# A change to a kernel

A Trainium2 kernel in Tile. Each change is traced through the code before it is run; then its result is given, and at the end why.

## The inputs

From the reference program:

~~~python
D_MODEL = 1024
BATCH = 1
SEQ = 2048
DEPTH = 1
CHUNK = 64
N_HEADS_TOTAL = 16
HEAD_DIM = D_MODEL // N_HEADS_TOTAL
N_HEADS_A = 4
LEFT_CHUNKS = 8
BAND = (LEFT_CHUNKS + 1) * CHUNK
MAX_REL = 128
N_HEADS_B = 4
Q_BLOCK = 128
N_HEADS_C = 8
DECAY_LORA = D_MODEL // 16
AAA_LORA = D_MODEL // 16
GATE_LORA = D_MODEL // 8
WIDTH_A = N_HEADS_A * HEAD_DIM
WIDTH_B = N_HEADS_B * HEAD_DIM
WIDTH_C = N_HEADS_C * HEAD_DIM
MIX_WIDTH = WIDTH_A + WIDTH_B + WIDTH_C
COLS_A = 3 * WIDTH_A
COLS_B = 3 * WIDTH_B + N_HEADS_B
COLS_C = 3 * WIDTH_C + DECAY_LORA + AAA_LORA + GATE_LORA
IN_COLS = COLS_A + COLS_B + COLS_C
C_SPLITS = [int(s) for s in np.cumsum([WIDTH_C, WIDTH_C, WIDTH_C, DECAY_LORA, AAA_LORA])]
D_FF = ((8 * D_MODEL // 3 + 127) // 128) * 128
CONV_W = 3
RMS_EPS = 1e-6
LNX_EPS = 64e-5
NEG_INF = -1e30
kernel_name = "hybrid_chunked_fox_rwkv7_convglu"
_drawn_inputs = setup_inputs
def setup_inputs(seed: int = 0) -> dict:
    key = jax.random.key(seed)
    ks = iter(jax.random.split(key, 32))
    nrm = lambda shape, s: jax.random.normal(next(ks), shape, jnp.float32) * s
    L = DEPTH
    return {
        "x": jax.random.normal(next(ks), (BATCH, SEQ, D_MODEL), jnp.float32),
        "mix_norm_g": 1.0 + nrm((L, D_MODEL), 0.02),
        "w_in": nrm((L, D_MODEL, IN_COLS), D_MODEL ** -0.5),
        "q_norm_a": 1.0 + nrm((L, HEAD_DIM), 0.02),
        "k_norm_a": 1.0 + nrm((L, HEAD_DIM), 0.02),
        "rel_bias": nrm((L, N_HEADS_A, 2 * MAX_REL + 1), 0.5),
        "q_norm_b": 1.0 + nrm((L, HEAD_DIM), 0.02),
        "k_norm_b": 1.0 + nrm((L, HEAD_DIM), 0.02),
        "forget_bias": 3.0 + nrm((L, N_HEADS_B), 0.5),
        "shift_mu": jax.random.uniform(next(ks), (L, COLS_C), jnp.float32),
        "w0": -2.0 + nrm((L, WIDTH_C), 0.5),
        "w2": nrm((L, DECAY_LORA, WIDTH_C), 0.5 * DECAY_LORA ** -0.5),
        "a0": nrm((L, WIDTH_C), 0.1),
        "a2": nrm((L, AAA_LORA, WIDTH_C), AAA_LORA ** -0.5),
        "g2": nrm((L, GATE_LORA, WIDTH_C), GATE_LORA ** -0.5),
        "k_k": 0.85 + nrm((L, N_HEADS_C, HEAD_DIM), 0.05),
        "k_a": 1.0 + nrm((L, N_HEADS_C, HEAD_DIM), 0.05),
        "r_k": nrm((L, N_HEADS_C, HEAD_DIM), 0.1),
        "lnx_g": 1.0 + nrm((L, WIDTH_C), 0.02),
        "lnx_b": nrm((L, WIDTH_C), 0.02),
        "w_out": nrm((L, MIX_WIDTH, D_MODEL), MIX_WIDTH ** -0.5),
        "ffn_norm_g": 1.0 + nrm((L, D_MODEL), 0.02),
        "w_up": nrm((L, D_MODEL, 2 * D_FF), D_MODEL ** -0.5),
        "conv_w": nrm((L, CONV_W, D_FF), CONV_W ** -0.5),
        "conv_b": nrm((L, D_FF), 0.02),
        "w_down": nrm((L, D_FF, D_MODEL), D_FF ** -0.5),
    }
def setup_inputs(seed=0):
    import zlib
    import numpy as np
    out = dict(_drawn_inputs(seed))
    spreads = {}
    factors = {'mix_norm_g': 3.333,
     'q_norm_a': 8.0,
     'k_norm_a': 8.0,
     'rel_bias': 3.243,
     'q_norm_b': 8.0,
     'k_norm_b': 8.0,
     'w2': 2.832,
     'a0': 3.545,
     'k_k': 7.831,
     'lnx_g': 8.0,
     'lnx_b': 7.6,
     'ffn_norm_g': 3.843,
     'conv_b': 5.876}
    for name, (base, spread) in spreads.items():
        noise = np.random.default_rng([zlib.crc32(name.encode()), seed]).standard_normal(out[name].shape)
        drawn = base * np.exp(spread * noise) if base else spread * noise
        out[name] = __import__('jax').numpy.asarray(drawn.astype(out[name].dtype))
    for name, factor in factors.items():
        out[name] = (out[name] * factor).astype(out[name].dtype)
    return out
~~~

## The kernel

This version passes the check below. Parts that the changes do not touch are left out, as marked.

~~~python
import collections
import functools
import itertools
import math
from contextlib import ExitStack
import concourse.bass as bass
import concourse.tile as tile
from concourse import mybir
from concourse._compat import with_exitstack
F32 = mybir.dt.float32
F32R = mybir.dt.float32r
BF16 = mybir.dt.bfloat16
AF = mybir.ActivationFunctionType
ALU = mybir.AluOpType
AX = mybir.AxisListType
PSUM = bass.MemoryType.PSUM
DRAM = bass.MemoryType.DRAM
P = 128
SEQ = 2048
DM = 1024
KT = DM // P
TB = 512
V = lambda nc: nc.vector
G_ = lambda nc: nc.gpsimd
LEV = {'acc': G_, 'w': G_, 'kka': V, 'kf': V, 'rk': V, 'n': V, 'l': V}
NEED = (8, 8, 8, 8, 8, 8, 8, 32)
AHEAD = 3
XG = 4
BUFS = {"fr": 8, "bk": 8, "bp": 4, "fl": 5, "wraw": 3, "wspl": 2, "xt": 4, "pr": 6, "st": 4, "raw": 3, "yh": 5, "xr": 3, "tmp": 5, "wu": 3, "s4": 4, "hid": 4, "x4": 4, "vv": 1}
PACE = 1
BL = ((0, 344), (688, 340), (1368, 340))
HN = 344
OUT = (1024, 2048)
NB = SEQ // TB
DFF = 2816
NF = DFF // P
CHUNK = 64
LN_EPS = 64e-5
RMS_EPS = 1e-6
DECAY = math.exp(-0.5)
NEG = -1e30
CB = 1540
PP = {}
_n = 0
for _name, _w in (
    ("mix_g", 8), ("ffn_g", 8), ("mu", 14), ("w0", 4), ("a0", 4), ("k_k", 4), ("k_a", 4),
    ("r_k", 4), ("lnx_g", 4), ("lnx_b", 4), ("qk_g", 4), ("rel0", 4), ("conv_w", 66), ("conv_b", 22),
    ("fb", 1),
):
    PP[_name] = (_n, _n + _w)
    _n += _w
NPP = _n
CC = {}
_n = 0
for _name, _w in (("ident", 128), ("ones", 128), ("blk", 128), ("ident2", 64), ("m12", 256)):
    CC[_name] = (_n, _n + _w)
    _n += _w
NCC = _n
EXT = 767
EXTT = 383
@with_exitstack
def trunk_kernel(ctx: ExitStack, tc: tile.TileContext, xT, w_in, pp, cst, cau, rel, relr, w2, a2, g2, w_out, w_up, w_down, out, dbg=None):
    nc = tc.nc
    dbg = dbg or {}
    mm = nc.tensor.matmul
    def f(ap):
        return ap.bitcast(F32)
    nc.scalar.preload_act_table_set("natural_log_exp_and_others")
    const = ctx.enter_context(tc.tile_pool(name="const", bufs=1))
    dram = ctx.enter_context(tc.tile_pool(name="dram", bufs=1, space=DRAM))
    pps = const.tile([P, NPP], F32, name="pps")
    csts = const.tile([P, 256], F32, name="csts")
    def par(name, i=0):
        a = PP[name][0] + i
        return pps[:, a : a + 1]
    def cn(name):
        a, b = CC[name]
        return csts[:, a:b] if b <= 256 else cst1[:, a - 256 : b - 256]
    ident = cn("ident")
    eps = const.tile([P, 4], F32, name="eps")
# ... lines 81 to 85 left out
    qkD = dram.tile([8, 2, P, SEQ], F32, name="qkD")
    vD = dram.tile([2, SEQ, 256], F32, name="vD")
    ckD = dram.tile([4, 2, SEQ], F32, name="ckD")
    yD = dram.tile([DM, SEQ], F32, name="yD")
    x2D = dram.tile([DM, SEQ], F32, name="x2D")
    extD = dram.tile([4, P, EXT], F32, name="extD")
    exttD = dram.tile([4, P, EXTT], F32, name="exttD")
    def split(hi, lo, src, hi_eng=None, lo_eng=None):
        (hi_eng or nc.scalar).copy(hi, src) if (hi_eng or nc.scalar) is nc.scalar else hi_eng.tensor_copy(out=hi, in_=src)
        (lo_eng or nc.vector).tensor_tensor(lo, src, f(hi), op=ALU.subtract)
    p1 = ExitStack()
    hTp = p1.enter_context(tc.tile_pool(name="hTp", bufs=1))
    xtp = p1.enter_context(tc.tile_pool(name="xtp", bufs=1))
    ws = p1.enter_context(tc.tile_pool(name="ws", bufs=1))
    wl = p1.enter_context(tc.tile_pool(name="wl", bufs=1))
    flp = p1.enter_context(tc.tile_pool(name="flp", bufs=BUFS["fl"]))
    sp = p1.enter_context(tc.tile_pool(name="sp", bufs=4))
    t2k = p1.enter_context(tc.tile_pool(name="t2k", bufs=1))
    c1 = p1.enter_context(tc.tile_pool(name="c1", bufs=1))
    lzp = p1.enter_context(tc.tile_pool(name="lzp", bufs=2))
    qd = p1.enter_context(tc.tile_pool(name="qd", bufs=2))
    scr = p1.enter_context(tc.tile_pool(name="scr", bufs=2, space=DRAM))
    ps_f = p1.enter_context(tc.tile_pool(name="ps_f", bufs=2, space=PSUM))
    ps_mm = p1.enter_context(tc.tile_pool(name="ps_mm", bufs=3, space=PSUM))
    ps_b = p1.enter_context(tc.tile_pool(name="ps_b", bufs=2, space=PSUM))
    ps_z = p1.enter_context(tc.tile_pool(name="ps_z", bufs=1, space=PSUM))
    def t512(name, tag, dt=F32):
        return (flp if tag == "fl" else t2k).tile([P, TB], dt, name=name, tag=tag, bufs=BUFS[tag])
    x0 = [t512("x0", "fr") for kt in range(KT)]
    for kt in range(KT):
        nc.sync.dma_start(out=x0[kt], in_=xT[kt * P : (kt + 1) * P, 0:TB])
    nc.sync.dma_start(out=pps, in_=pp)
    nc.sync.dma_start(out=csts, in_=cst[:, 0:256])
    cst1 = c1.tile([P, NCC - 256], F32, name="cst1")
    nc.sync.dma_start(out=cst1, in_=cst[:, 256:NCC])
    omu = c1.tile([P, 14], F32, name="omu")
    mu0 = PP["mu"][0]
    nc.vector.tensor_scalar(omu, pps[:, mu0 : mu0 + 14], -1.0, 1.0, op0=ALU.mult, op1=ALU.add)
    nwa = c1.tile([P, 8], F32, name="nwa")
    w00 = PP["w0"][0]
    nc.vector.tensor_scalar(nwa, pps[:, w00 : w00 + 8], -1.0, None, op0=ALU.mult)
    oka = c1.tile([P, 4], F32, name="oka")
    ka0 = PP["k_a"][0]
    nc.vector.tensor_scalar(oka, pps[:, ka0 : ka0 + 4], -1.0, 1.0, op0=ALU.mult, op1=ALU.add)
    qkg = c1.tile([P, 4], F32, name="qkg")
    qg0 = PP["qk_g"][0]
# ... lines 132 to 134 left out
    carry = c1.tile([P, 14], F32, name="carry")
    nc.vector.memset(carry, 0.0)
    ccar = c1.tile([4, 1], F32, name="ccar")
    nc.vector.memset(ccar, 0.0)
    smask = c1.tile([P, TB], F32, name="smask")
# ... lines 140 to 142 left out
    wa = c1.tile([P, TB], F32, name="wa")
    gg = c1.tile([P, TB], F32, name="gg")
# ... lines 145 to 147 left out
    one32 = c1.tile([P, 8, 32], F32, name="one32")
# ... lines 149 to 151 left out
    NR = 2
    KRs, DTs, NOs = [], [], []
    for r in range(NR):
        KR = c1.tile([P, 2, 8, 64], F32, name=f"KR{r}")
        DT = c1.tile([P, 8, P], F32, name=f"DT{r}")
        nc.gpsimd.memset(DT, 0.0)
        NO = c1.tile([P, 8, P], F32, name=f"NO{r}")
        nc.gpsimd.memset(NO, 0.0)
        KRs.append(KR), DTs.append(DT), NOs.append(NO)
    Ss = []
    for i in range(4):
        S = c1.tile([P, P], F32, name=f"S{i}")
        nc.vector.memset(S, 0.0)
        Ss.append(S)
    def load_w(src, n, lo_eng=None):
        w = src.shape[-1]
        raw = wl.tile([P, n, 1040 // n], F32, name="wraw", tag="wraw", bufs=BUFS["wraw"])
        nc.sync.dma_start(out=raw[:, :, 0:w], in_=src.rearrange("(k p) c -> p k c", p=P))
        hi, lo = (ws.tile([P, n, 1040 // n], F32R, name=m, tag=m, bufs=BUFS["wspl"]) for m in ("whi", "wlo"))
        split(hi[:, :, 0:w], lo[:, :, 0:w], raw[:, :, 0:w], None, lo_eng or LEV['w'](nc))
        return hi, lo
    def project(hT, c0):
        hi, lo = load_w(w_in[:, c0 : c0 + P], KT)
        ps = ps_mm.tile([P, TB], F32, name="mm")
        for kt in range(KT):
            mm(ps, hi[:, kt, 0:P], hT[kt][:, 0, :], start=(kt == 0), stop=False)
            mm(ps, hi[:, kt, 0:P], hT[kt][:, 1, :], start=False, stop=False)
            mm(ps, lo[:, kt, 0:P], hT[kt][:, 0, :], start=False, stop=(kt == KT - 1))
            yield 3
        return ps
    def mixed(hT, j, name, m=None):
        ps = yield from project(hT, CB + j * P)
        m = m or t512(name, "fr")
        nc.scalar.activation(m, ps, AF.Identity, scale=omu[:, j : j + 1])
        mu = par("mu", j)
        nc.vector.scalar_tensor_tensor(m[:, 1:TB], ps[:, 0 : TB - 1], mu, m[:, 1:TB], op0=ALU.mult, op1=ALU.add)
        nc.vector.scalar_tensor_tensor(
            m[:, 0:1], carry[:, j : j + 1], mu, m[:, 0:1], op0=ALU.mult, op1=ALU.add
        )
        nc.vector.tensor_copy(out=carry[:, j : j + 1], in_=ps[:, TB - 1 : TB])
        return m
    def sigmoid(dst, src, bias, scale, rows=slice(0, P)):
        nc.scalar.activation(dst, src, AF.Exp, scale=scale, bias=bias)
        nc.scalar.activation(dst, dst, AF.Ln, bias=one[rows])
        nc.scalar.activation(dst, dst, AF.Exp, scale=-1.0)
    def prepare(b, xs):
        acc = t512("acc", "fl")
        def load(kt):
            if b == 0:
                return x0[kt]
            xt = xtp.tile([P, TB], F32, name="xt", bufs=BUFS["xt"])
            nc.sync.dma_start(out=xt, in_=xT[kt * P : (kt + 1) * P, b * TB : (b + 1) * TB])
            return xt
        for kt in range(KT):
            sq = t512("sq", "fl") if kt else acc
            nc.scalar.activation(sq, load(kt), AF.Square)
            if kt:
                LEV['acc'](nc).tensor_tensor(acc, acc, sq, op=ALU.add)
        yield 12
        ps = ps_mm.tile([P, TB], F32, name="mm")
        mm(ps, cn("ones"), acc, start=True, stop=True)
        rsb = xtp.tile([P, TB], F32, name="rsb")
        nc.scalar.activation(rsb, ps, AF.Ln, scale=1.0 / DM, bias=eps[:, 0:1])
        nc.scalar.activation(rsb, rsb, AF.Exp, scale=-0.5)
        def normed(kt):
            xt = load(kt)
            nc.vector.scalar_tensor_tensor(xt, xt, par("mix_g", kt), rsb, op0=ALU.mult, op1=ALU.mult)
            return xt
        n = BUFS["xt"] if b else KT
        xs.extend([normed(kt) for kt in range(n)] + [functools.partial(normed, kt) for kt in range(n, KT)])
    def block_in(xs):
        hT = []
        for kt, xt in enumerate(xs):
            xt = xt() if callable(xt) else xt
            h = hTp.tile([P, 2, TB], F32R, name=f"hT{kt}")
            split(h[:, 0, :], h[:, 1, :], xt, None, LEV['l'](nc))
            hT.append(h)
        return hT
    def lora_in(hT, res):
        lwa = yield from mixed(hT, 12, "lwa", t2k.tile([P, TB], F32, name="lwa", tag="lwa", bufs=1))
        m = lwa[0:64, :]
        sigmoid(m, m, 0.0, -2.0, slice(0, 64))
        nc.scalar.activation(m, m, AF.Identity, scale=2.0, bias=eps[0:64, 3:4])
        lg = yield from mixed(hT, 13, "lg", t2k.tile([P, TB], F32, name="lg", tag="lgs", bufs=2))
        sigmoid(lg, lg, 0.0, -1.0)
        res.update(lwa=lwa, lg=lg)
    def lora(w, lo, i, rows, pool=ps_mm, name="mm"):
        ps = pool.tile([P, TB], F32, name=name)
        mm(ps, w[rows, i * P : (i + 1) * P], lo[rows, :], start=True, stop=True)
        return ps
    def rwkv_front(b, i, hT, lo, res):
        ring = (b * 4 + i) % NR
        KR, DT, NO = KRs[ring], DTs[ring], NOs[ring]
# ... lines 245 to 247 left out
        yield 8
        cum = t512("sigw", "fr")
        sigmoid(cum, wps, nwa[:, i : i + 1], -1.0)
        L = cum
        nc.vector.tensor_tensor_scan(L, smask, cum, 0.0, op0=ALU.mult, op1=ALU.add)
        E = t2k.tile([P, 8, 65], F32, name="E", tag="E", bufs=1)
        nc.gpsimd.memset(E[:, :, 0:1], 1.0)
        nc.scalar.activation(E[:, :, 1:65], L.rearrange("p (c t) -> p c t", t=64), AF.Exp, scale=-DECAY)
        Ei = L
        nc.scalar.activation(Ei, L, AF.Exp, scale=DECAY)
        a = t512("a", "fr")
        sigmoid(a, aps, nwa[:, 4 + i : 5 + i], -1.0)
        k = yield from mixed(hT, 4 + i, "k")
        sq = t512("sq", "fr")
        nc.scalar.activation(sq, k, AF.Square, scale=par("k_k", i))
        r = yield from mixed(hT, i, "r")
        sps = ps_mm.tile([P, TB], F32, name="mm")
        mm(sps, cn("blk"), sq, start=True, stop=True)
        yield 4
        rn = t512("rn", "fr")
        nc.vector.tensor_scalar(rn, sps, 1e-24, None, op0=ALU.max)
        nc.scalar.activation(rn, rn, AF.Ln)
        nc.scalar.activation(rn, rn, AF.Exp, scale=-0.5)
        kk = rn
        nc.vector.scalar_tensor_tensor(kk, k, par("k_k", i), rn, op0=ALU.mult, op1=ALU.mult)
        kka = t512("kka", "fr")
        LEV['kka'](nc).tensor_tensor(kka, kk, a, op=ALU.mult)
        kf = a
        nc.vector.tensor_scalar(a, a, par("k_a", i), oka[:, i : i + 1], op0=ALU.mult, op1=ALU.add)
        LEV['kf'](nc).tensor_tensor(kf, a, k, op=ALU.mult)
        AK = t2k.tile([P, 4, 4, 64], F32, name="AK", tag="AK", bufs=1)
# ... lines 279 to 285 left out
        EC = sp.tile([P, 2, 8], F32, name="EC")
        nc.vector.tensor_copy(out=EC[64:128, 0, :], in_=E[0:64, :, 64])
        nc.vector.tensor_copy(out=EC[64:128, 1, :], in_=E[64:128, :, 64])
        v = t2k.tile([P, TB], F32, name="v", tag="v", bufs=2)
        yield from mixed(hT, 8 + i, "v", v)
        LZ = lzp.tile([P, 4, 2, 2, 3, 64], F32, name="LZ")
        for pp_ in range(0, 4, 2):
            for hp in range(2):
                ps = ps_f.tile([P, 2, 2, P], F32, name="rw")
                rows = slice(hp * 64, hp * 64 + 64)
                for a_ in range(2):
                    for c in range(2):
                        pr = pp_ + a_
                        mm(ps[:, a_, c, :], AK[rows, pr, 2 * c : 2 * c + 2, :], KR[rows, 0:2, pr * 2 + c, :], start=True, stop=True)
                nc.vector.tensor_tensor(
                    LZ[:, pp_ : pp_ + 2, hp, :, 0:2, :].rearrange("p a c s t -> p a c (s t)"),
# ... lines 302 to 306 left out
            ps = ps_f.tile([P, 2, 2, 2, 64], F32, name="rw")
# ... lines 308 to 317 left out
        nD = scr.tile([32, 32, 32], F32, name="nD")
# ... lines 319 to 326 left out
        NT = qd.tile([P, 32, 32], F32, name="NT", bufs=1)
        T = qd.tile([P, 8, 32], F32, name="T", bufs=1)
# ... lines 329 to 334 left out
        tm = qd.tile([P, 80], F32, name="tm", bufs=1)
# ... lines 336 to 342 left out
        iD = scr.tile([32, 32, 32], F32, name="iD")
# ... lines 344 to 350 left out
        bps = ps_mm.tile([P, TB], F32, name="mm")
# ... lines 352 to 355 left out
        bD = scr.tile([P, TB], F32, name="bD")
        nc.sync.dma_start(out=bD, in_=bv)
        res.update(b=b, i=i, lg=lg, KR=KR, DT=DT, NO=NO, LZ=LZ, v=v, bD=bD, EC=EC)
    def rwkv_back(s):
        b, i, lg, KR, DT, NO, LZ, v, bD, EC = (s[n] for n in ("b", "i", "lg", "KR", "DT", "NO", "LZ", "v", "bD", "EC"))
        S = Ss[i]
        Yt = t512("Y", "bp")
        Y = Yt.rearrange("p (a h d) -> p a h d", a=4, h=2)
        halves = (0, 2)
        UVs, Rs, Y0s, Ws, QAs = {}, {}, {}, {}, {}
        for p0 in halves:
            ps = ps_b.tile([P, 2, 2, 2, 64], F32, name="rw")
# ... lines 368 to 371 left out
            UV = UVs[p0] = t512("UV", "bk").rearrange("p (a h c d) -> p a h c d", a=2, h=2, c=2)
            nc.scalar.copy(UV[64:128, :, :, 0, :], ps[0:64, 0])
            nc.vector.tensor_copy(out=UV[0:64, :, :, 1, :], in_=ps[64:128, 0])
            R = Rs[p0] = t512("R", "bk")
            nc.scalar.copy(R.rearrange("p (u s d) -> p u s d", u=4, s=2)[:, :, 0, :], ps[:, 1].rearrange("p a h d -> p (a h) d"))
        yield NEED[0]
        for p0 in halves:
            ps = ps_b.tile([P, 4, 64], F32, name="rw")
# ... lines 380 to 392 left out
        for p0 in halves:
            ps = ps_b.tile([P, 4, P], F32, name="rw")
# ... lines 395 to 399 left out
        for p0 in halves:
            ps = ps_b.tile([P, 4, P], F32, name="rw")
# ... lines 402 to 405 left out
        for p0 in halves:
            ps = ps_b.tile([P, 4, 2, 64], F32, name="rw")
            for u in range(4):
                mm(ps[:, u].rearrange("p s d -> p (s d)"), DT[:, p0 * 2 + u, :], Rs[p0][:, u * P : (u + 1) * P], start=True, stop=True)
            W = Ws[p0] = qd.tile([P, 4, 64], F32, name="W")
# ... lines 411 to 415 left out
        for p0 in halves:
            QA = QAs[p0] = t512("QA", "bk").rearrange("p (a c n) -> p a c n", a=2, c=2)
            for c in range(2):
                ps = ps_b.tile([P, 2, P], F32, name="rw")
# ... lines 420 to 436 left out
        for p0 in halves:
            z = ps_z.tile([P, 2, 2, 2, 64], F32, name="z")
# ... lines 439 to 451 left out
        st = sp.tile([P, 8], F32, name="st")
        nc.vector.tensor_reduce(st, Y8, axis=AX.X, op=ALU.add)
        nc.vector.tensor_scalar(st, st, 1.0 / 64, None, op0=ALU.mult)
        nc.vector.tensor_tensor(Y8, Y8, st.unsqueeze(2).to_broadcast([P, 8, 64]), op=ALU.subtract)
        ysq = t512("ysq", "bp")
        nc.scalar.activation(ysq, Yt, AF.Square)
        st2 = sp.tile([P, 8], F32, name="st2")
# ... lines 459 to 463 left out
        ps = ps_b.tile([P, TB], F32, name="rw")
        for pr in range(4):
            nc.tensor.transpose(ps[:, pr * P : (pr + 1) * P], Y[:, pr].rearrange("p h d -> p (h d)"), ident)
        yl = t512("yl", "bp")
        nc.scalar.activation(yl, ps, AF.Identity, scale=par("lnx_g", i), bias=par("lnx_b", i))
# ... lines 469 to 474 left out
    def qk_in(b, hT, n):
        ts_ = slice(b * TB, (b + 1) * TB)
        ps = yield from project(hT, (0, 128, 256, 384, 768, 896, 1024, 1152)[n])
# ... lines 478 to 480 left out
        sps = ps_mm.tile([P, TB], F32, name="mm")
# ... lines 482 to 486 left out
        nc.vector.scalar_tensor_tensor(rn, ps, g, rn, op0=ALU.mult, op1=ALU.mult)
# ... lines 488 to 492 left out
    def v_in(b, hT, g):
# ... lines 494 to 497 left out
        for tt in range(4):
            ps = ps_mm.tile([P, TB], F32, name="mm")
# ... lines 500 to 506 left out
            vs = qd.tile([P, 260], F32, name="vs", bufs=2)
            nc.scalar.copy(vs[:, 0:n], ps[:, 0:n])
            nc.sync.dma_start(out=vD[g, b * TB + tt * P : b * TB + (tt + 1) * P, :], in_=vs[:, 0:256])
            if g == 1:
                lfp = ps_f.tile([P, TB], F32, name="rw")
# ... lines 512 to 516 left out
        ts_ = slice(b * TB, (b + 1) * TB)
# ... lines 518 to 529 left out
        ch = t512("ch", "fl", F32R)[0:4, :]
# ... lines 531 to 551 left out
    def weave(back, *streams):
        stream = itertools.chain(*streams)
        for need in back or ():
            while need > 0:
                w = next(stream, None)
                if w is None:
                    break
                need -= w
        for _ in stream:
            pass
    def fill(b, hT, names):
        return pipelined([v_in(b, hT, int(n[1])) if n[0] == "v" else qk_in(b, hT, int(n[1])) for n in names.split()])
    plan = ["q0 q1 v0", "q2 q3", "q4 q5 v1", "q6 q7", ""]
    last = ["", "q0", "q2", "v0", ""]
    def bias_rows():
        for n, src, dst, c0 in ((EXT, rel, extD, 512), (EXTT, relr, exttD, 0)):
            row = wl.tile([4, 1040], F32, name="row", tag="wraw", bufs=BUFS["wraw"])
            nc.sync.dma_start(out=row[:, c0 : c0 + 255], in_=src[:, 1:256])
            flat = slice(1, 512) if c0 else slice(255, EXTT)
            nc.sync.dma_start(out=row[:, n : n + 1], in_=rel[:, 0:1])
            nc.vector.tensor_copy(out=row[:, flat], in_=row[:, n : n + 1].to_broadcast([4, flat.stop - flat.start]))
            if c0:
                nc.vector.tensor_copy(out=row[:, 0:1], in_=row[:, n : n + 1])
            rowD = dram.tile([4, n], F32, name="rowD")
# ... lines 576 to 581 left out
    for b in range(NB):
        hT = block_in(xs)
        xs = []
        jobs = plan if b + 1 < NB else last
        lo = {}
        for i in range(4):
            res = {}
            weave(
                back,
                lora_in(hT, lo) if i == 0 else (),
                rwkv_front(b, i, hT, lo, res),
                prepare(b + 1, xs) if i == 2 and b + 1 < NB else (),
                fill(b, hT, jobs[i]),
            )
            back = rwkv_back(res)
            if b == 1 and i == 1:
                bias_rows()
    weave(None, fill(b, hT, "q1 q3 v1"))
# ... lines 600 to 602 left out
    c3 = p3.enter_context(tc.tile_pool(name="c3", bufs=1, side="right"))
    p2 = ExitStack()
    w3 = p2.enter_context(tc.tile_pool(name="w3", bufs=2, side="right"))
    cA = p2.enter_context(tc.tile_pool(name="cA", bufs=1))
    hd0 = p2.enter_context(tc.tile_pool(name="hd0", bufs=1))
    qp = p2.enter_context(tc.tile_pool(name="qp", bufs=1))
    sm = p2.enter_context(tc.tile_pool(name="sm", bufs=3))
    c2 = p2.enter_context(tc.tile_pool(name="c2", bufs=1))
    hd1 = p2.enter_context(tc.tile_pool(name="hd1", bufs=1))
    pt = p2.enter_context(tc.tile_pool(name="pt", bufs=BUFS["pr"]))
    ps_s = p2.enter_context(tc.tile_pool(name="ps_s", bufs=1, space=PSUM))
    ps_t = p2.enter_context(tc.tile_pool(name="ps_t", bufs=BUFS["st"], space=PSUM))
    ps_o = p2.enter_context(tc.tile_pool(name="ps_o", bufs=2, space=PSUM))
    idb = c2.tile([P, P], BF16, name="idb")
    nc.vector.tensor_copy(out=idb, in_=ident)
    caub = c2.tile([P, 2, P], BF16, name="caub")
    cauf = c2.tile([P, 2, P], F32, name="cauf")
    nc.sync.dma_start(out=cauf, in_=cau)
    nc.vector.tensor_copy(out=caub, in_=cauf)
    TS = cA.tile([P, 4, 640], F32, name="TS")
    TR = cA.tile([P, 4, 256], F32, name="TR")
    def bias(h):
        a = extD[h].rearrange("q j -> (q j)")[127 : 127 + P * (EXT - 1)]
        nc.sync.dma_start(out=TS[:, h, :], in_=a.rearrange("(q j) -> q j", q=P)[:, 0:640])
        a = exttD[h].rearrange("q j -> (q j)")[127 : 127 + P * (EXTT - 1)]
        nc.sync.dma_start(out=TR[:, h, :], in_=a.rearrange("(q j) -> q j", q=P)[:, 0:256])
        nc.gpsimd.memset(TS[0:64, h, 576:640], NEG)
        nc.gpsimd.memset(TS[64:128, h, 0:64], NEG)
        nc.gpsimd.memset(TR[64:128, h, 0:64], NEG)
    NQ = 4
    KVs, Qs = [], []
    for r, hd in enumerate((hd0, hd1)):
        K1 = hd.tile([P, SEQ], F32R, name=f"K1{r}")
        K2 = hd.tile([70, SEQ], F32R, name=f"K2{r}")
        V = hd.tile([P, 16, P], F32, name=f"V{r}")
        nc.gpsimd.memset(f(K2[64:68, :]), 1.0)
        nc.gpsimd.memset(V[:, :, 64:128], 1.0)
        KVs.append((K1, K2, V))
    for r in range(NQ):
        Q1 = qp.tile([P, TB], F32R, name=f"Q1{r}")
        Q2 = qp.tile([70, TB], F32R, name=f"Q2{r}")
        QM = qp.tile([70, TB], F32R, name=f"QM{r}")
        for q in (Q2, QM):
            nc.gpsimd.memset(f(q[64:70, :]), 1.0)
        nc.gpsimd.memset(f(QM[64:68, :]), 0.0)
        Qs.append((Q1, Q2, QM))
    def head(n, c=0, parts=1):
        g, h = divmod(n, 4)
        qt, hp = g * 4 + h // 2, h % 2
        rows = slice(hp * 64, hp * 64 + 64)
        K1, K2, V = KVs[n % 2]
        ts_ = slice(c * SEQ // parts, (c + 1) * SEQ // parts)
        js = slice(c * 16 // parts, (c + 1) * 16 // parts)
        nc.sync.dma_start(out=f(K1[0:64, ts_]), in_=qkD[qt + 2, 0, rows, ts_])
        nc.sync.dma_start(out=f(K1[64:128, ts_]), in_=qkD[qt + 2, 1, rows, ts_])
        nc.sync.dma_start(out=f(K2[0:64, ts_]), in_=qkD[qt + 2, 0, rows, ts_])
        if g == 1:
            nc.sync.dma_start(out=f(K2[68:70, ts_]), in_=ckD[h, :, ts_])
        nc.sync.dma_start(out=V[:, js, 0:64], in_=vD[g, ts_, h * 64 : h * 64 + 64].rearrange("(j p) d -> p j d", p=P))
    def queries(n, qb):
        g, h = divmod(n, 4)
        qt, hp = g * 4 + h // 2, h % 2
        rows = slice(hp * 64, hp * 64 + 64)
        tq = slice(qb * TB, (qb + 1) * TB)
        Q1, Q2, QM = Qs[(n * 4 + qb) % NQ]
        nc.sync.dma_start(out=f(Q1[0:64, :]), in_=qkD[qt, 0, rows, tq])
        nc.sync.dma_start(out=f(Q1[64:128, :]), in_=qkD[qt, 0, rows, tq])
        nc.sync.dma_start(out=f(Q2[0:64, :]), in_=qkD[qt, 1, rows, tq])
        if g == 1:
            nc.sync.dma_start(out=f(QM[0:64, :]), in_=qkD[qt, 0, rows, tq])
    def shift(n, qb):
# ... lines 674 to 676 left out
        M = sm.tile([P, 4], F32, name="M")
        for il in range(4):
# ... lines 679 to 681 left out
            if g == 0:
                j0 = max(0, i - 4)
                nk = (i + 1 - j0) * P
                ps = ps_s.tile([P, 1024], F32, name="s")
                junk = sm.tile([P, 640], BF16, name="sj", bufs=2)
                if nk <= 512:
                    nn = max(nk, 256)
                    mm(ps[:, 0:nn], Q1[0:64, qs], K1[0:64, j0 * P : j0 * P + nn], start=True, stop=True)
                    sv, tv, ja = ps[:, 0:nk], TS[:, h, 640 - nk : 640], junk[:, 0:nk]
                else:
                    for hf in range(2):
                        k0 = j0 * P + hf * 320
                        mm(ps[:, hf * 512 : hf * 512 + 320], Q1[0:64, qs], K1[0:64, k0 : k0 + 320], start=True, stop=True)
                    sv = ps.rearrange("p (a k) -> p a k", a=2)[:, :, 0:320]
                    tv = TS[:, h, :].rearrange("p (a k) -> p a k", a=2)
                    ja = junk.rearrange("p (a k) -> p a k", a=2)
                nc.vector.tensor_tensor_reduce(ja, sv, tv, 1.0, -3e38, op0=ALU.add, op1=ALU.max, accum_out=m)
                yield
            else:
                n_all = (i + 1) * P
                m2 = sm.tile([P, 2], F32, name="m2") if n_all > 1024 else None
                for k0 in range(0, n_all, 1024):
                    nk = min(1024, n_all - k0)
                    ps = ps_s.tile([P, 1024], F32, name="s")
                    for s0 in range(0, nk, 512):
                        n1 = min(512, nk - s0)
                        last = k0 + s0 + n1 == n_all
                        nn = max(n1, 256)
                        mm(ps[:, s0 : s0 + nn], QM[:, qs], K2[:, k0 + s0 : k0 + s0 + nn], start=True, stop=not last)
                        if last:
                            mm(ps[:, s0 + n1 - P : s0 + n1], idb, caub[:, 0, :], start=False, stop=True)
                    mo = m if m2 is None else m2[:, k0 // 1024 : k0 // 1024 + 1]
                    nc.vector.tensor_reduce(mo, ps[:, 0:nk], axis=AX.X, op=ALU.max)
                    yield
                if m2 is not None:
                    nc.vector.tensor_tensor(m, m2[:, 0:1], m2[:, 1:2], op=ALU.max)
        mp = ps_s.tile([P, 1024], F32, name="s")
# ... lines 719 to 728 left out
    def attend(n, qb):
        g, h = divmod(n, 4)
        K1, K2, V = KVs[n % 2]
        Q1, Q2, QM = Qs[(n * 4 + qb) % NQ]
        ex = 68 if g == 0 else 70
        ops = ps_o.tile([P, TB], F32, name="o")
        order = [0, 1, 2, 3] + ([-1, -2, -3, -4] if g == 0 else list(range(-1, -4 * qb - 1, -1)))
        order = [jl for jl in order if 4 * qb + jl >= 0]
        for idx, jl in enumerate(order):
            j = 4 * qb + jl
            lo = max(0, jl * P)
            hi = min(TB, jl * P + 640) if g == 0 else TB
            clo, chi = (lo, hi) if hi - lo >= 256 else ((0, 256) if lo == 0 else (256, 512))
            ps = ps_t.tile([P, TB], F32, name="st")
            ks = slice(j * P, (j + 1) * P)
            diag = g == 1 and jl >= 0
            mm(ps[:, clo:chi], K1[:, ks], Q1[:, clo:chi], start=True, stop=False)
            mm(ps[:, clo:chi], K2[0:ex, ks], Q2[0:ex, clo:chi], start=False, stop=not diag)
            if diag:
                mm(ps[:, lo : lo + P], idb, caub[:, 1, :], start=False, stop=True)
            pr = pt.tile([P, TB], F32, name="pr")
            if g == 0:
                n0, n1 = max(lo, jl * P), min(hi, jl * P + 256)
                if n1 > n0:
                    nr = pt.tile([P, 256], F32, name="nr", bufs=2)
                    a0 = n0 - jl * P
                    nc.vector.tensor_tensor(nr[:, 0 : n1 - n0], ps[:, n0:n1], TR[:, h, a0 : a0 + n1 - n0], op=ALU.add)
                    nc.scalar.activation(pr[:, n0:n1], nr[:, 0 : n1 - n0], AF.Exp)
                f0 = max(lo, jl * P + 256)
                e0 = min(hi, jl * P + 576)
                if e0 > f0:
                    nc.scalar.activation(pr[:, f0:e0], ps[:, f0:e0], AF.Exp, bias=par("rel0", h))
                if hi > e0:
                    nc.gpsimd.memset(pr[0:64, e0:hi], 0.0)
                    nc.scalar.activation(pr[64:128, e0:hi], ps[64:128, e0:hi], AF.Exp, bias=par("rel0", h)[64:128])
            else:
                nc.scalar.activation(pr[:, lo:hi], ps[:, lo:hi], AF.Exp)
            def weigh(idx=idx, j=j, lo=lo, hi=hi, pr=pr):
                mm(ops[:, lo:hi], V[:, j, :], pr[:, lo:hi], start=(idx == 0), stop=(idx == len(order) - 1))
                if idx == len(order) - 1:
                    finish(g, h, qb, ops)
            pending.append(weigh)
            if len(pending) > AHEAD:
                pending.popleft()()
            yield len(order)
    def finish(g, h, qb, ops):
        rl = pt.tile([64, TB], F32, name="rl", bufs=2)
        nc.scalar.activation(rl, ops[64:128, :], AF.Ln)
        nc.scalar.activation(rl, rl, AF.Exp, scale=-1.0)
        yo = pt.tile([64, TB], F32, name="yo", bufs=2)
        nc.vector.tensor_tensor(yo, ops[0:64, :], rl, op=ALU.mult)
        nc.gpsimd.dma_start(out=yD[g * 256 + h * 64 : g * 256 + h * 64 + 64, qb * TB : (qb + 1) * TB], in_=yo)
    wo = c3.tile([P, 2, KT, DM], F32R, name="wo")
    def load_wo(kt):
        raw = w3.tile([P, DM], F32, name="wor")
        nc.sync.dma_start(out=raw, in_=w_out[kt * P : (kt + 1) * P, :])
        split(wo[:, 0, kt, :], wo[:, 1, kt, :], raw)
    units = [(n, qb) for n in range(8) for qb in range(4)]
    shifts = [shift(*u) for u in units]
# ... lines 788 to 792 left out
    for u in range(2):
        for _ in shifts[u]:
            pass
    for c in (2, 3):
        head(0, c, 4)
# ... lines 798 to 800 left out
    for u, (n, qb) in enumerate(units):
        if qb == 1 and n + 1 < 8:
            head(n + 1)
        sh = shifts[u + 2] if u + 2 < len(units) else ()
        k = 0
        for step, total in enumerate(attend(n, qb)):
            if step == AHEAD and 4 <= u + 3 < len(units):
                queries(*units[u + 3])
            k += 8
            while k >= total:
                next(sh, None) if sh else None
                k -= total
        for _ in sh:
            pass
        if qb == 3:
            load_wo(n)
    while pending:
        pending.popleft()()
    p2.close()
    p4 = ExitStack()
    wr4 = p4.enter_context(tc.tile_pool(name="wr4", bufs=BUFS["raw"]))
    c4 = p4.enter_context(tc.tile_pool(name="c4", bufs=1))
    ps_x = p4.enter_context(tc.tile_pool(name="ps_x", bufs=8, space=PSUM))
    y3 = p3.enter_context(tc.tile_pool(name="y3", bufs=2, side="right"))
    def raw4(shape):
        return wr4.tile(shape, F32, name="raw", tag="raw")
    def bank():
        return ps_x.tile([P, TB], F32, name="ps", tag="ps")
    rsb = [c4.tile([P, 2 * HN], F32, name=f"rsb{b}") for b in range(len(BL))]
    def build(Bs, b, src, tmp):
        n = BL[b][1]
        for j in range(4):
            h1, h2 = src(j), src(j + 4)
            for kt, h in ((j, h1), (j + 4, h2)):
                nc.vector.scalar_tensor_tensor(
                    h[:, 0 : 2 * n], h[:, 0 : 2 * n], par("ffn_g", kt), rsb[b][:, 0 : 2 * n], op0=ALU.mult, op1=ALU.mult
                )
            b11, b12, b21, b22 = h1[:, 0:n], h1[:, n : 2 * n], h2[:, 0:n], h2[:, n : 2 * n]
            t1, t2, t3, t4 = (tmp()[:, 0:n] for _ in range(4))
            nc.gpsimd.tensor_tensor(t3, b22, b12, op=ALU.subtract)
            nc.gpsimd.tensor_tensor(t2, t3, b11, op=ALU.add)
            nc.gpsimd.tensor_tensor(t1, b12, b11, op=ALU.subtract)
            nc.gpsimd.tensor_tensor(t4, t2, b21, op=ALU.subtract)
            for p, o in enumerate((b11, b21, t2, t3, t1, b22, t4)):
                split(Bs[p][:, j, 0, 0:n], Bs[p][:, j, 1, 0:n], o)
                yield
    def factors():
        return [c4.tile([P, 4, 2, HN], F32R, name=f"B{p}") for p in range(7)]
    def tmp3():
        return y3.tile([P, HN], F32, name="tmp", tag="tmp", bufs=BUFS["tmp"])
    Y0 = [y3.tile([P, 2 * HN], F32, name=f"Y0{ct}", bufs=1) for ct in range(KT)]
    work, todo = iter(()), None
    for b, (t0, n) in enumerate(BL):
        for hf in range(2):
            ts_ = slice(t0 + hf * n, t0 + hf * n + n)
            cs = slice(hf * n, hf * n + n)
            pss = [bank()[:, 0:n] for ct in range(KT)]
            for k in range(KT):
                kt = (k + 4) % KT
                yr = raw4([P, HN])[:, 0:n]
                nc.sync.dma_start(out=yr, in_=yD[kt * P : (kt + 1) * P, ts_])
                yh = y3.tile([P, 2, HN], F32R, name="yh", bufs=BUFS["yh"])[:, :, 0:n]
                split(yh[:, 0], yh[:, 1], yr)
                for ct in range(KT):
                    ch = slice(ct * P, (ct + 1) * P)
                    mm(pss[ct], wo[:, 0, kt, ch], yh[:, 0], start=(k == 0), stop=False)
                    mm(pss[ct], wo[:, 0, kt, ch], yh[:, 1], start=False, stop=False)
                    mm(pss[ct], wo[:, 1, kt, ch], yh[:, 0], start=False, stop=(k == KT - 1))
                if k == 3 and todo is not None:
                    todo()
                    todo = None
                    if b == 1 and hf == 0:
                        Bs = factors()
                        work = build(Bs, 0, lambda kt: Y0[kt], tmp3)
                for _ in itertools.islice(work, 2):
                    pass
            acc = rsb[b][:, cs]
            for ct in range(KT):
                xt = Y0[ct][:, cs] if b == 0 else y3.tile([P, HN], F32, name="xr", bufs=BUFS["xr"])[:, 0:n]
                nc.sync.dma_start(out=xt, in_=xT[ct * P : (ct + 1) * P, ts_])
                nc.vector.tensor_tensor(xt, xt, pss[ct], op=ALU.add)
                nc.sync.dma_start(out=x2D[ct * P : (ct + 1) * P, ts_], in_=xt)
                sq = tmp3()[:, 0:n] if ct else acc
                nc.scalar.activation(sq, xt, AF.Square)
                if ct:
                    (nc.vector if ts_.stop == SEQ else nc.gpsimd).tensor_tensor(acc, acc, sq, op=ALU.add)
            def stats(r=acc, n=n):
                ps = bank()[:, 0:n]
                mm(ps, cn("ones"), r, start=True, stop=True)
                nc.scalar.activation(r, ps, AF.Ln, scale=1.0 / DM, bias=eps[:, 0:1])
                nc.scalar.activation(r, r, AF.Exp, scale=-0.5)
            todo = stats
    for _ in work:
        pass
    p3.close()
    a4 = p4.enter_context(tc.tile_pool(name="a4", bufs=1))
    ws4 = p4.enter_context(tc.tile_pool(name="ws4", bufs=BUFS["wu"]))
    wd4 = p4.enter_context(tc.tile_pool(name="wd4", bufs=2))
    s4 = p4.enter_context(tc.tile_pool(name="s4", bufs=BUFS["s4"]))
    hb4 = p4.enter_context(tc.tile_pool(name="hb4", bufs=BUFS["hid"]))
    u4 = p4.enter_context(tc.tile_pool(name="u4", bufs=4))
    t4 = p4.enter_context(tc.tile_pool(name="t4", bufs=2))
    x4 = p4.enter_context(tc.tile_pool(name="x4", bufs=BUFS["x4"]))
    gcar = a4.tile([P, NF, 2], F32, name="gcar")
    nc.vector.memset(gcar, 0.0)
    G = 2
    cw0, cb0 = PP["conv_w"][0], PP["conv_b"][0]
    def tmp4():
        return u4.tile([P, HN], F32, name="u", tag="u")
    def up_w(fi):
        raws = []
        for part in range(2):
            raw = raw4([P, KT, P])
            nc.sync.dma_start(out=raw, in_=w_up[fi, part])
            raws.append(raw)
        (a11, a12), (a21, a22) = ((r[:, 0:4], r[:, 4:8]) for r in raws)
        s1, s2, s3, s_4 = (s4.tile([P, 4, P], F32, name="S", tag="S") for _ in range(4))
        nc.gpsimd.tensor_tensor(s1, a21, a22, op=ALU.add)
        nc.gpsimd.tensor_tensor(s2, s1, a11, op=ALU.subtract)
        nc.gpsimd.tensor_tensor(s3, a11, a21, op=ALU.subtract)
        nc.gpsimd.tensor_tensor(s_4, a12, s2, op=ALU.subtract)
        return a11, a12, s2, s3, s1, s_4, a22
    def ffn_up(Bs, left, fi, n):
        def product(p):
            whl = ws4.tile([P, 2, 4, P], F32R, name="wu")
            split(whl[:, 0], whl[:, 1], left[p])
            ps = bank()[:, 0:n]
            for kt in range(4):
                mm(ps, whl[:, 0, kt, :], Bs[p][:, kt, 0, 0:n], start=(kt == 0), stop=False)
                mm(ps, whl[:, 0, kt, :], Bs[p][:, kt, 1, 0:n], start=False, stop=False)
                mm(ps, whl[:, 1, kt, :], Bs[p][:, kt, 0, 0:n], start=False, stop=(kt == 3))
            return ps
        gt = t4.tile([P, 2 + 2 * HN], F32, name="gt")
        vv = t4.tile([P, 2 * HN], F32, name="vv", bufs=BUFS["vv"])
        u, u3 = tmp4()[:, 0:n], tmp4()[:, 0:n]
        nc.gpsimd.tensor_copy(out=gt[:, 0:2], in_=gcar[:, fi, :])
        nc.scalar.copy(u, product(0))
        nc.vector.tensor_tensor(gt[:, 2 : 2 + n], u, product(1), op=ALU.add)
        p4 = product(6)
        nc.vector.tensor_tensor(u, u, product(2), op=ALU.add)
        nc.vector.tensor_tensor(u3, u, product(3), op=ALU.add)
        nc.vector.tensor_tensor(vv[:, 0:n], u3, p4, op=ALU.subtract)
        ps = product(4)
        nc.vector.tensor_tensor(u, u, ps, op=ALU.add)
        nc.vector.tensor_tensor(vv[:, n : 2 * n], u3, ps, op=ALU.add)
        nc.vector.tensor_tensor(gt[:, 2 + n : 2 + 2 * n], u, product(5), op=ALU.add)
        nc.gpsimd.tensor_copy(out=gcar[:, fi, :], in_=gt[:, 2 * n : 2 * n + 2])
        cv = t4.tile([P, 2 * HN], F32, name="cv")[:, 0 : 2 * n]
        cw = [pps[:, cw0 + tap * NF + fi : cw0 + tap * NF + fi + 1] for tap in range(3)]
        nc.scalar.activation(cv, gt[:, 2 : 2 + 2 * n], AF.Identity, scale=cw[2], bias=pps[:, cb0 + fi : cb0 + fi + 1])
        for tap in (1, 0):
            nc.vector.scalar_tensor_tensor(cv, gt[:, tap : tap + 2 * n], cw[tap], cv, op0=ALU.mult, op1=ALU.add)
        nc.scalar.activation(cv, cv, AF.Silu)
        nc.vector.tensor_tensor(cv, cv, vv[:, 0 : 2 * n], op=ALU.mult)
        hid = hb4.tile([P, 2, 2 * HN], F32R, name="hid")
        split(hid[:, 0, 0 : 2 * n], hid[:, 1, 0 : 2 * n], cv)
        return hid
    def down_w(fi):
        raw = raw4([P, DM])
        nc.sync.dma_start(out=raw, in_=w_down[fi * P : (fi + 1) * P, :])
        wd = wd4.tile([P, 2, DM], F32R, name="wd")
        split(wd[:, 0], wd[:, 1], raw, None, nc.gpsimd)
        return wd
    def ffn_down(acc, grp, n):
        for ct in range(KT):
            ch = slice(ct * P, (ct + 1) * P)
            for hf in range(2):
                cs = slice(hf * n, hf * n + n)
                ps = bank()[:, 0:n]
                for u, (hid, wd) in enumerate(grp):
                    mm(ps, wd[:, 0, ch], hid[:, 0, cs], start=(u == 0), stop=False)
                    mm(ps, wd[:, 0, ch], hid[:, 1, cs], start=False, stop=False)
                    mm(ps, wd[:, 1, ch], hid[:, 0, cs], start=False, stop=(u == G - 1))
                nc.vector.tensor_tensor(acc[ct][:, cs], acc[ct][:, cs], ps, op=ALU.add)
                yield
    left_ = None
    for b, (t0, n) in enumerate(BL):
        ts_ = slice(t0, t0 + 2 * n)
        acc = [a4.tile([P, 2 * HN], F32, name=f"acc{ct}") for ct in range(KT)]
        for ct in range(KT):
            nc.sync.dma_start(out=acc[ct][:, 0 : 2 * n], in_=x2D[ct * P : (ct + 1) * P, ts_])
        ready, work = [], iter(())
        for fi in range(NF):
            left = left_ if left_ is not None else up_w(fi)
            ready.append(ffn_up(Bs, left, fi, n))
            if todo is not None:
                todo()
                todo = None
            left_ = up_w((fi + 1) % NF) if fi + 1 < NF or b + 1 < len(BL) else None
            if G < len(ready) and fi < NF - G:
                for _ in ffn_down(acc, list(zip(ready, wds)), n):
                    pass
                ready = ready[G:]
            if fi % G == 0 and fi < NF - G:
                wds = [down_w(fi + u) for u in range(G)]
        if b + 1 < len(BL):
            t1, n1 = BL[b + 1]
            def load(kt, t1=t1, n1=n1):
                xt = x4.tile([P, 2 * HN], F32, name="x4")
                nc.sync.dma_start(out=xt[:, 0 : 2 * n1], in_=x2D[kt * P : (kt + 1) * P, t1 : t1 + 2 * n1])
                return xt
            Bs = factors()
            work = build(Bs, b + 1, load, tmp4)
        while ready:
            for _ in ffn_down(acc, list(zip(ready, wds)), n):
                for _ in itertools.islice(work, PACE):
                    pass
            ready = ready[G:]
            if ready:
                wds = [down_w(NF - G + u) for u in range(G)]
        for _ in work:
            pass
        for ct in range(KT):
            nc.sync.dma_start(out=out[ct * P : (ct + 1) * P, ts_], in_=acc[ct][:, 0 : 2 * n])
    p4.close()
    for name, t in (("yD", yD), ("x2D", x2D), ("qkD", qkD), ("vD", vD), ("ckD", ckD)):
        if name in dbg:
            nc.sync.dma_start(out=dbg[name], in_=t)
def lay_out(inputs):
# ... lines 1020 to 1022 left out
    def cols(a, n):
        return np.ascontiguousarray(a.reshape(n, P).T)
    pk = np.zeros((P, NPP), f32)
    def put(name, a):
        pk[: a.shape[0], PP[name][0] : PP[name][1]] = a
# ... lines 1028 to 1049 left out
    return {
        "xT": np.ascontiguousarray(g["x"][0].T),
        "w_in": np.ascontiguousarray(g["w_in"][0]),
        "pp": pk,
# ... lines 1054 to 1060 left out
        "w_out": np.ascontiguousarray(g["w_out"][0]),
        "w_up": np.ascontiguousarray(g["w_up"][0].reshape(KT, P, 2, NF, P).transpose(3, 2, 1, 0, 4)),
        "w_down": np.ascontiguousarray(g["w_down"][0]),
    }
_INS = ["xT", "w_in", "pp", "cst", "cau", "rel", "relr", "w2", "a2", "g2", "w_out", "w_up", "w_down"]
def kernel(**inputs):
    import concourse.bacc as _bacc
    import concourse.tile as _tile
    from concourse.bass_utils import run_bass_kernel_spmd as _run
    nc = _bacc.Bacc("TRN2", target_bir_lowering=False, num_devices=1)
    data = lay_out(inputs)
    arrays, args = {}, []
    for name in _INS:
        arrays[f"in_{name}_dram"] = data[name]
        args.append(nc.dram_tensor(f"in_{name}_dram", data[name].shape, F32, kind="ExternalInput").ap())
    args.append(nc.dram_tensor("out_0_dram", OUT, F32, kind="ExternalOutput").ap())
# ... lines 1077 to 1081 left out
~~~

## The check

Each version is built for the chip and then run in the instruction-level simulator with its race detector on. The run must end, and the outputs must be finite and agree with the reference within bounds. A version can fail by a data race, a semaphore race, a deadlock, NaN or inf, wrong values, a read of memory that it has not written, or a refusal by the build. The simulator fills memory that was never written with NaN and refuses most reads of bytes that still belong to an earlier tile. Tile gives a tile its slot at its first write; tiles of one tag take their slots in the order in which the code first writes them, while other ready work may be reordered; a deadlock over slots is found when the kernel is built. The race detector takes semaphore waits and drains, with what follows from them, as order. Queue order serves between TensorE's matmuls and transposes, except in the row-tile case below; on another engine it does not order a compute instruction's write after an earlier compute instruction's read, whatever the distance. It also counts as data races, when nothing orders them, two engines on one PSUM bank and 32-partition quadrant, reads included; two matmuls from different row tiles of one tiling mode into one bank and quadrant; and two Pool instructions in which different Q7 cores both read or both write the same 16 partitions, the cores being counted from each operand's start partition. A wait on an engine's compute instruction covers its earlier compute instructions. Most reads of SBUF or PSUM bytes last written under another tensor's name are refused, padding included.

## Change 1, to the kernel above

~~~diff
--- before.py
+++ after.py
@@ -26,8 +26,10 @@
 NEED = (8, 8, 8, 8, 8, 8, 8, 32)
 AHEAD = 3
 XG = 4
-BUFS = {"fr": 8, "bk": 8, "bp": 4, "fl": 5, "wraw": 3, "wspl": 2, "xt": 4, "pr": 6, "st": 4, "raw": 3, "yh": 5, "xr": 3, "tmp": 5, "wu": 3, "s4": 4, "hid": 4, "x4": 4, "vv": 1}
+BUFS = {"fr": 8, "bk": 8, "bp": 4, "fl": 5, "wraw": 3, "wspl": 2, "xt": 4, "pr": 6, "st": 4, "raw": 3, "yh": 6, "xr": 3, "tmp": 5, "wu": 3, "s4": 4, "hid": 4, "x4": 4, "vv": 1}
 PACE = 1
+KSTAT = 2
+WPACE = 5
 BL = ((0, 344), (688, 340), (1368, 340))
 HN = 344
 OUT = (1024, 2048)
@@ -848,9 +850,9 @@
         return [c4.tile([P, 4, 2, HN], F32R, name=f"B{p}") for p in range(7)]
     def tmp3():
         return y3.tile([P, HN], F32, name="tmp", tag="tmp", bufs=BUFS["tmp"])
-    Y0 = [y3.tile([P, 2 * HN], F32, name=f"Y0{ct}", bufs=1) for ct in range(KT)]
-    work, todo = iter(()), None
+    work, todo, Y = iter(()), None, None
     for b, (t0, n) in enumerate(BL):
+        done = Y
         for hf in range(2):
             ts_ = slice(t0 + hf * n, t0 + hf * n + n)
             cs = slice(hf * n, hf * n + n)
@@ -866,18 +868,23 @@
                     mm(pss[ct], wo[:, 0, kt, ch], yh[:, 0], start=(k == 0), stop=False)
                     mm(pss[ct], wo[:, 0, kt, ch], yh[:, 1], start=False, stop=False)
                     mm(pss[ct], wo[:, 1, kt, ch], yh[:, 0], start=False, stop=(k == KT - 1))
-                if k == 3 and todo is not None:
+                if k == KSTAT and todo is not None:
                     todo()
                     todo = None
                     if b == 1 and hf == 0:
                         Bs = factors()
-                        work = build(Bs, 0, lambda kt: Y0[kt], tmp3)
-                for _ in itertools.islice(work, 2):
+                        work = build(Bs, 0, lambda kt, done=done: done[kt], tmp3)
+                for _ in itertools.islice(work, WPACE):
                     pass
+            if hf == 0:
+                for _ in work:
+                    pass
+                Y = [y3.tile([P, 2 * HN], F32, name=f"Y{ct}", bufs=1) for ct in range(KT)]
+                for ct in range(KT):
+                    nc.sync.dma_start(out=Y[ct][:, 0 : 2 * n], in_=xT[ct * P : (ct + 1) * P, t0 : t0 + 2 * n])
             acc = rsb[b][:, cs]
             for ct in range(KT):
-                xt = Y0[ct][:, cs] if b == 0 else y3.tile([P, HN], F32, name="xr", bufs=BUFS["xr"])[:, 0:n]
-                nc.sync.dma_start(out=xt, in_=xT[ct * P : (ct + 1) * P, ts_])
+                xt = Y[ct][:, cs]
                 nc.vector.tensor_tensor(xt, xt, pss[ct], op=ALU.add)
                 nc.sync.dma_start(out=x2D[ct * P : (ct + 1) * P, ts_], in_=xt)
                 sq = tmp3()[:, 0:n] if ct else acc
~~~

### Trace

1. The diff, hunk by hunk.
 - `BUFS["yh"]` goes 5 to 6: one more slot of `[P, 2, HN]` F32R in pool `y3`. `KSTAT = 2` and `WPACE = 5` are new constants.
 - `Y0` (eight tiles made once before the loop) goes. `Y` starts as None and `done = Y` is taken at the top of each `b`.
 - `todo()` moves from k == 3 to k == 2. `build` reads `done[kt]` in place of `Y0[kt]`, and `islice(work, 2)` becomes 5.
 - A new block at `hf == 0`, after the k loop, drains `work`, makes eight new tiles `Y{ct}` with bufs=1, and fills each from `xT` over both halves.
 - The per-half `xT` load and the `xr` tiles go. `xt` is always `Y[ct][:, cs]`.

2. Space in `y3`. The added `yh` slot is 2 * 344 * 4 = 2752 bytes per partition. The removed `xr` tag frees 3 * 344 * 4 = 4128. The eight `Y{ct}` tiles take 8 * 2752 = 22016, the same as the former `Y0{ct}`. The net is 1376 bytes less, so space closes.

3. Shapes and who writes `Y`. For b=0, t0=0, n=344: `Y[ct][:, 0:688]` is loaded from `xT[..., 0:688]`; hf=0 uses columns 0:344, hf=1 uses 344:688. For b=1, n=340: columns 0:680 are loaded from 688:1368, and `cs` is 0:340 and 340:680. For b=2 the load is 1368:2048, ending at SEQ. Columns 680:688 stay unwritten in b=1 and b=2, but every read is bounded by `cs` or, in `build`, by `2 * n` with n=344 on block 0, whose tile is full. No unwritten read here.

4. Is the lambda bound to the right tiles? `done=done` is bound when the lambda is made, at b=1, hf=0, k=2. At the top of b=1, `done = Y` is still block 0's list, so `build(Bs, 0, ...)` reads block 0. That binding closes even though `Y` is reassigned later in the same half.

5. Is `work` exhausted before the new `Y`? `build` yields 4 * 7 = 28 times. From k=2 to k=7 there are six turns of 5, which is 30, so the generator finishes in the k loop and `for _ in work: pass` has nothing left. All readers of block 0's `Y` are therefore traced ahead of the new tiles. In code order, the release of old `Y{ct}` precedes the first write of new `Y{ct}`. What remains is whether that release can actually happen.

6. PSUM banks over one half. `ps_x` has bufs=8 and `bank()` always uses tag `ps`. One tile `[P, 512]` F32 is 2048 bytes, a whole bank, and the Trainium skill (PSUM) gives 8 banks per partition, so no ninth exists. `pss = [bank()[:, 0:n] for ct in range(KT)]` takes eight, each first written by the k=0 matmul with `start=(k == 0)`. They are all held until read by `nc.vector.tensor_tensor(xt, xt, pss[ct], op=ALU.add)` after the k loop. `stats` calls `bank()` too, at k == 2, after those eight first writes. Its tile is the ninth of the tag, so it needs one of this half's `pss[ct]` released.

7. Does that already stop the half b=0, hf=1? The stats of hf=0 are called at k=2 there. Their matmul lacks a slot, while the matmuls of k=3..7 write tiles that already have theirs and can go ahead. Then the adds read `pss[0]` and write `Y[0][:, 344:688]`, which was loaded during hf=0 and depends on no statistics. `pss[0]` is released, stats gets its bank, and `rsb[0][:, 0:344]` is finished. This half closes.

8. The half b=1, hf=0. `todo` is now the statistics of b=0, hf=1, whose `r` is `rsb[0][:, 344:688]`. The eight `pss` of this half take every bank at k=0, reusing those released by the previous half's adds and stats. At k=2 the stats matmul `mm(ps, cn("ones"), r, ...)` needs a bank. The only releases available are this half's `pss[ct]`, through the adds with `xt = Y[ct][:, cs]`.

9. What do those adds need? `Y[ct]` is now a new tile of tag `Y{ct}` with bufs=1. Its first write is `nc.sync.dma_start(out=Y[ct][:, 0 : 2 * n], in_=xT[...])`, which needs block 0's `Y{ct}` released. Block 0's tile is last used by `build`: it scales `h[:, 0 : 2 * n]` in place with `rsb[b][:, 0 : 2 * n]`, then the quadrant sums and `split` read it.

10. What does `build` need? `rsb[0][:, 0:688]` covers columns 344:688, which the pending stats write with `AF.Ln` and `AF.Exp` from their bank. So: stats needs a bank; a bank needs an add on some new `Y{ct}`; that add needs its DMA; the DMA needs the old `Y{ct}`; the old `Y{ct}` needs `build`; `build` needs stats. The chain closes on itself.

11. Can any choice of `ct` break it? `build` takes j and j + 4 for j=0..3, so all eight old tiles are scaled by the full-width `rsb[0]`; none is released early. Can stats take its bank before the eight `pss`? Tiles of a tag are first written in code order, and the k=0 writes precede the stats matmul. Can reordering help? It moves only ready work, and every member of the cycle is blocked. In the former code, b=1 used `xr` tiles from their own tag, so the adds ran without `build`; that independence is what the diff took away.

12. Remaining places. The wider `WPACE` changes only trace position. `tmp3` tiles of `build` precede those of the squares, whose adds are blocked in any case. The x2D store of b=0 reads `Y` before `build` overwrites it, and Tile tracks that pair. The operands are legal: Vector adds take SBUF and one PSUM input, and the DMAs touch SBUF and DRAM only.

13. Weighing. Steps 6 and 8 to 11 give a cycle over slots at b=1, hf=0, fixed by counts of 8 banks and bufs=1 and independent of schedule. Nothing found in the other steps competes with it. The forecast is a deadlock over slots, found while the kernel is built.

Verdict before the run: it deadlocks (chance of passing: 4 in 100).

### Result

The version deadlocked.

~~~text
DeadlockException: Deadlock detected!
Tile Y0_15209 (needed by I-15217, InstDMACopy from kernel.py::884) is waiting for a slot of tag 'Y0' (without tag= or offset=, a tile's tag is its name) of pool 'y3' (bufs=1); all of that tag's slots are held by Y0_14526.
Tile Y1_15210 (needed by I-15218, InstDMACopy from kernel.py::884) is waiting for a slot of tag 'Y1' (without tag= or offset=, a tile's tag is its name) of pool 'y3' (bufs=1); all of that tag's slots are held by Y1_14527.
Tile Y2_15211 (needed by I-15219, InstDMACopy from kernel.py::884) is waiting for a slot of tag 'Y2' (without tag= or offset=, a tile's tag is its name) of pool 'y3' (bufs=1); all of that tag's slots are held by Y2_14528.
Tile Y3_15212 (needed by I-15220, InstDMACopy from kernel.py::884) is waiting for a slot of tag 'Y3' (without tag= or offset=, a tile's tag is its name) of pool 'y3' (bufs=1); all of that tag's slots are held by Y3_14529.
Tile Y4_15213 (needed by I-15221, InstDMACopy from kernel.py::884) is waiting for a slot of tag 'Y4' (without tag= or offset=, a tile's tag is its name) of pool 'y3' (bufs=1); all of that tag's slots are held by Y4_14530.
Tile Y5_15214 (needed by I-15222, InstDMACopy from kernel.py::884) is waiting for a slot of tag 'Y5' (without tag= or offset=, a tile's tag is its name) of pool 'y3' (bufs=1); all of that tag's slots are held by Y5_14531.
Tile Y6_15215 (needed by I-15223, InstDMACopy from kernel.py::884) is waiting for a slot of tag 'Y6' (without tag= or offset=, a tile's tag is its name) of pool 'y3' (bufs=1); all of that tag's slots are held by Y6_14532.
Tile Y7_15216 (needed by I-15224, InstDMACopy from kernel.py::884) is waiting for a slot of tag 'Y7' (without tag= or offset=, a tile's tag is its name) of pool 'y3' (bufs=1); all of that tag's slots are held by Y7_14533.
[cut]
~~~

## Trying a fix

Steps 8 to 11 found it: new Y0_15209 to Y7_15216 wait on Y0_14526 to Y7_14533, held for `build`, which needs pending stats without a bank; the message is cut after Y7. Repair: write the stats bank before `pss[7]`; a second set of Y tiles lacks space.

~~~diff
--- before.py
+++ after.py
@@ -866,4 +866,7 @@
                 for ct in range(KT):
                     ch = slice(ct * P, (ct + 1) * P)
+                    if b == 1 and hf == 0 and k == 0 and ct == KT - 1:
+                        todo()
+                        todo = None
                     mm(pss[ct], wo[:, 0, kt, ch], yh[:, 0], start=(k == 0), stop=False)
                     mm(pss[ct], wo[:, 0, kt, ch], yh[:, 1], start=False, stop=False)
@@ -872,7 +875,7 @@
                     todo()
                     todo = None
-                    if b == 1 and hf == 0:
-                        Bs = factors()
-                        work = build(Bs, 0, lambda kt, done=done: done[kt], tmp3)
+                if k == KSTAT and b == 1 and hf == 0:
+                    Bs = factors()
+                    work = build(Bs, 0, lambda kt, done=done: done[kt], tmp3)
                 for _ in itertools.islice(work, WPACE):
                     pass
~~~

At b=1, hf=0 seven banks are first written, then the stats bank takes the eighth, freed by the previous half's adds. Its two activations free it for `pss[7]`, so `build` can finish and release the old Y tiles. At b=2 no `build` holds them, so late stats can wait. No tile is added and `build` still exhausts in 30 steps. The remaining risk is a later fault hidden by the build error, such as a space total with left-out lines. Chance of passing: 88 in 100.

The patched version passed the check.

The run confirms that `stats` before `pss[7]` closes the slot cycle for the check; the patched version was not run on a chip. It cures the fault. At `b == 1`, `hf == 0` it gives up `KSTAT`: 7 * 3 = 21 matmuls precede `stats`, not 72. Calling `todo()` before the k loop would also serve. "Its two activations free it": only the `AF.Ln` reads the bank. "exhausts in 30 steps": 28 yields; six turns allow 30.

## Why change 1 failed

The rule is the code order of first writes within a tag: a ninth tile of `ps` gets no bank until one of the eight is released (the Trainium skill on PSUM gives the eight). Before change 1, later blocks added into `xr` tiles of their own tag, so at `b == 1`, `hf == 0` the first adds freed banks without `build`, and one bank is all that `stats` needs.

On a chip. The build stops while the instructions are being ordered, so no program exists and nothing reaches a chip.

The trace in hindsight. Steps 6 and 8 to 11 decided it and hold, save for the close of step 11. Recounted: 2 * 344 * 4 = 2752, 3 * 344 * 4 = 4128, net 1376 bytes less, 4 * 7 = 28 yields against six turns of 5. The first result settles that old `Y{ct}` tiles keep their slots; the bank link is not in the printed part of the message. The patched version bears that link out: it changes only where `stats` takes its bank in that half, and it builds. Its pass also agrees with step 7's clearance of `b == 0`, `hf == 1`, which it leaves as it was. Step 11 says too much of the former code with "so the adds ran without `build`". The tag `xr` had three slots, and the squares that release them from `ct == 1` on write `tmp` tiles that come after those of `build`. So only the adds of `ct` 0 to 3 needed no `build` at `b == 1`, `hf == 0`; they were enough to free a bank for `stats`.

To carry over. When separately tagged tiles are merged into one bufs=1 tile reused per block, follow what releases its last reader. If that reader needs a pending result whose PSUM bank is freed only by work on the new tile, with all eight banks first written earlier, the slots form a cycle.
